# A change to a kernel

A Trainium2 kernel in raw Bass. Each change is traced through the code before it is run; then its result is given, and at the end why.

## The inputs

From the reference program:

~~~python
D_MODEL = 1024
BATCH = 1
SEQ = 512
DEPTH = 1
DEC_BATCH = 1
DEC_SEQ = 1024
PAST_LEN = 128
RMS_EPS = 1e-6
ATT_HEADS = 4
ATT_QK_DIM = 64
ATT_V_DIM = 2 * ATT_QK_DIM
ATT_WIDTH = ATT_HEADS * ATT_V_DIM
ROPE_DIM = ATT_QK_DIM // 4
ROPE_THETA = 500000.0
Q_BLOCK = 128
SSM_HEADS = 8
SSM_HEAD_DIM = 64
SSM_WIDTH = SSM_HEADS * SSM_HEAD_DIM
SSM_GROUPS = 2
SSM_STATE = 128
CONV_WIDTH = 5
CHUNK = 128
DT_MIN = 0.001
DT_MAX = 0.1
MIX_WIDTH = ATT_WIDTH + SSM_WIDTH
Q_COLS = ATT_HEADS * 2 * ATT_QK_DIM
K_COLS = ATT_HEADS * 2 * ATT_QK_DIM
V_COLS = ATT_WIDTH
Z_COLS = SSM_WIDTH
XBC_COLS = SSM_WIDTH + 2 * SSM_GROUPS * SSM_STATE
DT_COLS = 2 * SSM_HEADS
IN_COLS = Q_COLS + K_COLS + V_COLS + Z_COLS + XBC_COLS + DT_COLS
IN_SPLITS = (Q_COLS, Q_COLS + K_COLS, Q_COLS + K_COLS + V_COLS,
             Q_COLS + K_COLS + V_COLS + Z_COLS,
             Q_COLS + K_COLS + V_COLS + Z_COLS + XBC_COLS)
N_EXPERTS = 16
EXPERT_FF = 1024
CAPACITY_FACTOR = 2
~~~

The reference program's inputs, by name, type and shape:

~~~text
x_prompt: float32 [1, 512, 1024]
x_sample: float32 [1, 1024, 1024]
norm1_g: float32 [1, 1024]
w_in: float32 [1, 1024, 3088]
lam_qk: float32 [1, 4, 64]
attn_sub_g: float32 [1, 128]
conv_w: float32 [1, 5, 1024]
conv_b: float32 [1, 1024]
dt_bias: float32 [1, 2, 8]
a_log: float32 [1, 2, 8]
d_skip: float32 [1, 8]
ssm_norm_g: float32 [1, 512]
w_out: float32 [1, 1024, 1024]
norm2_g: float32 [1, 1024]
w_router: float32 [1, 1024, 16]
w_gate: float32 [1, 16, 1024, 1024]
w_up: float32 [1, 16, 1024, 1024]
w_down: float32 [1, 16, 1024, 1024]
final_g: float32 [1024]
~~~

## The kernel

This version passes the check below. Parts that the changes do not touch are left out, as marked.

~~~python
from contextlib import ExitStack
import concourse.bass as bass
from concourse import mybir
ALU = mybir.AluOpType
ACT = mybir.ActivationFunctionType
AX = mybir.AxisListType
F32 = mybir.dt.float32
F32R = mybir.dt.float32r
BF16 = mybir.dt.bfloat16
U32 = mybir.dt.uint32
P = 128
D = 1024
KT = D // P
CW = 256
BLK = 512
# ... lines 16 to 27 left out
NT = 12
CONV_AT = (3, 5, 7, 9, 11, 13, 15, 17)
CHOOSE_AT = (0, 0, 1, 1, 2, 4, 6, 8, 10, 12, 16, 18, 19, 20, 21, 22)
FIRST_CHUNK = {0: 0, 1: 12, 2: 28}
# ... lines 32 to 43 left out
CST = {n: (i * P, i * P + P) for i, n in enumerate(("ident", "cum_f", "cum_b", "neg_f", "neg_b", "rot", "ones"))}
NCST = P * len(CST)
class Order:
    def __init__(self, engine, sem):
        self.engine, self.sem, self.n = engine, sem, 0
    def step(self, ins):
        self.n += 1
        ins.then_inc(self.sem, 1)
    def wait(self):
        self.engine.wait_ge(self.sem, self.n)
    def link(self, ins):
        self.step(ins)
        self.wait()
def hybrid_encoder(nc, x, w_in, w_out, w_moe, params, consts, rope, gains, y):
# ... lines 58 to 60 left out
    def at(name, kb, shape, dt=F32):
        return nc.alloc_sbuf_tensor_at(name, shape, dt, offset=base + int(kb * KB) // 32 * 32)
    def sem(name):
        return ctx.enter_context(nc.semaphore(name))
    with ctx:
        wraw = at("wraw", 0, [P, 2, KT * CW])
        whi = at("whi", 16, [P, 2, KT, CW], F32R)
        wlo = at("wlo", 32, [P, 2, KT, CW], F32R)
# ... lines 69 to 76 left out
        conv_acc = [at("conv_acc0", S0, [P, 1024]), at("conv_acc1", S0 + 16, [P, 1024])]
        cos_t = at("cos_t", S0 + 4, [P, BLK])
        sin_t = at("sin_t", S0 + 6, [P, BLK])
# ... lines 80 to 85 stand in the diff
                for s in range(2)]
        wgtT = at("wgtT", S0 + 16, [P, 2, 1024])
        oatt = at("oatt", S0, [P, 8, 512])
# ... lines 89 to 106 left out
        x0 = at("x0", S0, [P, 8, CW])
# ... lines 108 to 111 left out
        x2 = at("x2", 128, [P, 8, D])
        h2 = at("h2", S0, [P, 4, D])
        h2T = at("h2T", 84, [P, 2, KT, P])
        gain2 = at("gain2", 92, [P, D])
# ... lines 116 to 121 left out
        xe_s = at("xe_s", 48, [P, D])
        xe_p = at("xe_p", 52, [64, D])
        xe_h = at("xe_h", 52, [P, D // 2])
# ... lines 125 to 130 left out
        ye_s = at("ye_s", 88, [P, D])
        ye_p = at("ye_p", 92, [64, D])
        tp = at("tp", 96, [64, 2, 2 * CW])
        whi_x = at("whi_x", 128, [P, 2, KT, CW], F32R)
        wlo_x = at("wlo_x", 144, [P, 2, KT, CW], F32R)
        wraw_x = at("wraw_x", S0, [P, 2, KT * CW])
        old = (MOE_CHUNK % 2, 1 - MOE_CHUNK % 2)
        moe_raw = [wraw[:, old[0], :], wraw[:, old[1], :], wraw_x[:, 0, :], wraw_x[:, 1, :]]
# ... lines 139 to 142 left out
        fin = at("fin", 100, [P, 7, D])
        fix_p = at("fix_p", S0 + 20, [64, D])
        gain = at("gain", 184.5, [P, D])
        junk = at("junk", 188.5, [P, D], BF16)
# ... lines 147 to 150 left out
        small = at("small", o, [P, 8, NT])
# ... lines 152 to 181 left out
        mark2 = at("mark2", o + 4.7, [1, 16])
# ... lines 183 to 189 left out
        h2_dram = nc.dram_tensor("h2_scratch", (NT * P, D), F32).ap()
        h2_halves = h2_dram.rearrange("r (h d) -> (r h) d", h=2)
        acc_dram = nc.dram_tensor("acc_scratch", (NT * P, D), F32).ap()
# ... lines 193 to 198 left out
        ident = c("ident")
        fixed_in = sem("fixed_in")
        gain_in = sem("gain_in")
# ... lines 202 to 207 left out
        xin_in = [sem("xin_in0"), sem("xin_in1")]
# ... lines 209 to 242 left out
                                                            sem("h2_turned"), sem("h2T_out"))
        rows_out = [sem(f"rows_out{i}") for i in range(4)]
# ... lines 245 to 252 stand in the diff
        first_turn, first_hi, first_lo = sem("first_turn"), sem("first_hi"), sem("first_lo")
        tile_done, red_done, silu_done, hm_done = sem("tile_done"), sem("red_done"), sem("silu_done"), sem("hm_done")
# ... lines 255 to 263 left out
        block = ctx.enter_context(nc.Block())
        def place(b, m):
# ... lines 266 to 271 stand in the diff
            return {0: 0, 1: TPB, 2: 0}[b]
        def chunk_used(eng, g):
            if g < 0:
                return
            for s in (1, 0):
                if g >= FIRST_OUT_CHUNK[s] and (s == 1 or g < FIRST_CHUNK[2]):
                    nt = SEQS[s][1]
                    done = 4 * SEQS[0][1] if s else 0
                    eng.wait_ge(op_done, done + nt * (g - FIRST_OUT_CHUNK[s] + 1))
                    return
            b = max(b for b in range(3) if g >= FIRST_CHUNK[b])
            j = g - FIRST_CHUNK[b]
            eng.wait_ge(col_done, NM * b + (2 * j + 2 if j < NCH - 1 else NM))
# ... lines 285 to 309 left out
        def final_tile(n):
            if n < 11:
                return fin[:, n % 7, :]
            return moe_raw[0][:, 0:D]
# ... lines 314 to 317 left out
        def chunk_split(eng, e, j):
            eng.wait_ge(w_lo_done, e * ECH + MOE_CHUNK + j + 1)
# ... lines 320 to 324 left out
        def att_part(nt, jo, i):
            half = i % 2 if jo == 0 else 0
            return pb[out_banks(nt, jo, i)[0]][:, CW * half:CW * half + CW]
        def ssm_part(nt, jo, i, g):
            return pb[out_banks(nt, jo, i)[1]][:, CW * g:CW * g + CW]
# ... lines 330 to 349 left out
        def phase(eng, n, but=None):
            for s in (phase_act, phase_dve, phase_pool):
                if s is not but:
# ... lines 353 to 360 stand in the diff
                    sp.wait_ge(w_lo_done, g - 1)
                sp.dma_start(wraw[:, g % 2, :], src).then_inc(raw_in[g % 2], 16)
            def swap_rows(s, b, m):
                i = m % 2
                if m == 8 and b != 1:
                    sp.wait_ge(tmp_clear, s + 1)
                if m < 10 and b:
                    sp.wait_ge(z_out[i], 16 * 2 * b)
                if m >= 10:
                    sp.wait_ge(rot_out, NR * b + m - 9)
                sp.wait_ge(col_out, NM * b + m + 1)
                for r in (0, 64):
# ... lines 373 to 390 stand in the diff
                    if j == 2:
                        phase(sp, 7 * s + 3)
                        nt = SEQS[s][1]
                        for cc in range(nt):
                            k, ch = 8 * s + cc, nt - 1 - cc
                            if cc >= 2:
                                sp.wait_ge(z_used, k - 1)
                            sp.dma_start(zin[:, k % 2, :].rearrange("p (j l) -> p j l", j=4),
                                         z_dram[blocks[ch // TPB]][:, :, (ch % TPB) * P:(ch % TPB + 1) * P]
                                         ).then_inc(z_in[k % 2], 16)
                    load(FIRST_OUT_CHUNK[s] + j, w_out[j])
            load(MOE_CHUNK, w_moe[0])
            load(MOE_CHUNK + 1, w_moe[1])
            phase(sp, 13)
            for i in (2, 3):
                sp.dma_start(moe_raw[i], w_moe[i]).then_inc(moe_raw_in[i][0], 16)
            def load_moe(e, j):
                sp.wait_ge(w_lo_done, e * ECH + (MOE_CHUNK + j + 1))
                i = ECH * ((j + 4) // ECH) + moe_src[(j + 4) % ECH]
                sp.dma_start(moe_raw[j % 4], w_moe[bass.ds(e * ECH + i, 1), :, :].rearrange("a p n -> (a p) n")
                             ).then_inc(moe_raw_in[j % 4][0], 16)
            def load_final(n):
                if n == 7:
                    sp.wait_ge(y_out, 16 * 4)
                if n >= 6:
                    sp.wait_ge(fss, squared(n - 6))
                sp.dma_start(final_tile(n), acc_dram[final_rows(n), :]).then_inc(y_in[n % 6], 16)
            def store_final(n):
                sp.wait_ge(fy, n + 1)
                sp.dma_start(y[final_rows(n), :], final_tile(n)).then_inc(y_out, 16)
            with sp.Fori(0, LATE) as e:
                for j in range(ECH):
                    load_moe(e, j)
            for j in range(ECH):
                load_moe(LATE, j)
                if j == 5:
                    sp.wait_ge(scattered, LATE + 1)
# ... lines 428 to 430 left out
            for j in range(ECH - 4):
                chunk_split(sp, last, j)
                sp.dma_start(moe_raw[j % 4], w_moe[last * ECH + moe_src[j + 4]]).then_inc(moe_raw_in[j % 4][0], 16)
                if j < 4:
                    store_final(j)
                if j == 5:
                    sp.wait_ge(scattered, last + 1)
                if j >= 5:
                    load_final(j - 1)
            chunk_split(sp, last, 8)
            for n in range(7, NT):
                load_final(n)
            sp.wait_ge(fix_out, 16)
            for n in range(4, NT):
                store_final(n)
            sp.wait_ge(end_out, 32)
        @block.gpsimd
# ... lines 448 to 459 stand in the diff
                if s:
                    phase(pool, ph, phase_pool)
                for b in blocks:
# ... lines 463 to 471 stand in the diff
                        for t in (TPB, TPB + 1):
                            load_tile(t)
                    for at_, m in enumerate(ORDER):
                        if b == 0 and at_ in (10, 22):
                            load_tile(6 if at_ == 10 else 7)
# ... lines 477 to 513 left out
                for d in range(2):
                    own.step(pool.tensor_copy(
                        a_dir[:, d, 0:16 * nt].rearrange("p (t n) -> p t n", n=16)[:, :, 8 * d:8 * d + 8],
                        dts[:, 6, 0:16 * nt].rearrange("p (t n) -> p t n", n=16)[:, :, 8 * d:8 * d + 8]))
                own.step(pool.tensor_copy(ident_r[:, :], ident))
                own.step(pool.tensor_copy(neg_r[:, :], c("neg_b")))
# ... lines 520 to 573 left out
                pool.dma_start(gain2[:, :], gains[1]).then_inc(gain_in, 16)
# ... lines 575 to 635 left out
            pool.dma_start(gain[:, :], gains[2]).then_inc(gain_in, 16)
# ... lines 637 to 660 left out
        def _(act):
            own = Order(act, own_act)
            tables = []
            ended = []
            def split(g):
                act.wait_ge(raw_in[g % 2], 16 * (g // 2 + 1))
                chunk_used(act, g - 2)
# ... lines 668 to 675 stand in the diff
            def tokens_hi(t, parts=(0, 1)):
                toks = slice(t % TPB * P, t % TPB * P + P)
                for q in parts:
                    act.wait_ge(h_turned, 2 * t + q + 1)
                    act.activation(ht_hi[:, 4 * q:4 * q + 4, toks],
                                   turn_bank(t, q).rearrange("p (k n) -> p k n", k=4), ACT.Copy
                                   ).then_inc(ht_hi_done, 1)
            def end():
# ... lines 684 to 686 left out
                act.activation(mark[0:1, 4:5], mark[0:1, 5:6], ACT.Copy).then_inc(phase_act, 1)
            def use_table(function):
                tables.append(function)
                act.activation(mark2[0:1, len(tables):len(tables) + 1], mark2[0:1, 0:1], function)
            def squares(act, s, a):
                t0, nt = SEQS[s][0:2]
                h, i = (4 * a) // nt, (4 * a) % nt
                act.wait_ge(o_scaled, t0 + a + 1)
                if t0 + a:
# ... lines 696 to 709 stand in the diff
            first_split(slice(KT // 2, KT)).then_inc(w_hi_done, 1)
            tokens_hi(0)
            tokens_hi(1)
            rms(2)
            rms(3)
            for s, (t0, nt, blocks, cap) in enumerate(SEQS):
# ... lines 716 to 719 left out
                def k_hi(h, halves):
                    if h >= 2:
                        act.wait_ge(sc_done, 2 * (4 * t0 + nt * (h - 1)))
                    for c_ in halves:
                        act.activation(khl[64 * c_:64 * c_ + 64, h % 2, c_, 0:L], kT[64 * c_:64 * c_ + 64, h, 0:L], ACT.Copy
                                       ).then_inc(khi_done, 1)
                def q_hi(a, pieces):
# ... lines 727 to 729 left out
                    for c_, half in pieces:
                        act.activation(qhl[64 * half:64 * half + 64, a % 2, c_, :],
                                       qT[64 * c_:64 * c_ + 64, h, i * P:i * P + BLK], ACT.Copy
                                       ).then_inc(qhi_done, 1)
                for b in blocks:
                    if b == 0:
                        tokens_hi(2)
                        tokens_hi(3)
                        act.wait_ge(fixed_in, 32)
                        act.wait_ge(own_dve, 9)
                        act.activation(lamt[:, 2:4], lamt[:, 0:2], ACT.Exp).then_inc(own_act, 1)
                        act.activation(stat[:, 0, :], p_("a_log"), ACT.Exp).then_inc(own_act, 1)
                        own.n = 4
                    elif b == 1:
                        tokens_hi(6)
                        tokens_hi(7)
                    else:
                        tokens_hi(10)
                        tokens_hi(11)
                    for at_, m in enumerate(ORDER):
                        n = place(b, m)
                        if at_ % 2 == 0 and at_ < 24:
                            split(FIRST_CHUNK[b] + at_ // 2 + 1)
# ... lines 753 to 757 left out
                        if b == 0 and at_ == 2:
                            act.wait_ge(dt_in, 16)
                            act.activation(w_dt[:, :, 0:16], w_dt_raw[:, :, :], ACT.Copy).then_inc(dt_hi_done, 1)
# ... lines 761 to 777 left out
                        if m < 8:
                            ins = act.activation(xbc[:, m, 2 + tok:2 + tok + BLK], src, ACT.Copy)
                        elif m == DT:
                            r = NR * b + 12
                            act.wait_ge(rot_out, r - 1)
                            ins = act.activation(stage[0:32, r % 2, :], src[0:32, :], ACT.Copy)
                        elif m < 20:
# ... lines 785 to 787 left out
                            ins = act.activation(stage[:, r % 2, :], src, ACT.Copy, scale=0.125 if m < 12 else 1.0)
# ... lines 789 to 803 left out
                for u in range(4 * nt + 2):
                    U = 4 * t0 + u
                    if u < 4 * nt:
                        sl = prob[s][u % 2]
                        for c_ in range(2):
# ... lines 809 to 811 left out
                            act.activation(sl[:, c_, 0:L], psum[:, 1024 * c_:1024 * c_ + L], ACT.Exp,
                                           bias=ostat[:, 0, 2 * (u % 2) + c_:2 * (u % 2) + c_ + 1],
                                           accum_out=ostat[:, 1, 2 * (u % 2) + c_:2 * (u % 2) + c_ + 1]
# ... lines 815 to 817 left out
                    if u >= 2:
# ... lines 819 to 823 left out
                        act.activation(wgtT[:, w % 2, 0:L], psum[:, 2048:2048 + L], ACT.Copy).then_inc(wt_out, 1)
# ... lines 825 to 841 left out
                for i in range(nt):
                    act.wait_ge(ot_done, t0 + i + 1)
                    act.activation(qT[:, :, i * P:(i + 1) * P], pb[4 + i % 2][:, :].rearrange("p (h n) -> p h n", h=4),
                                   ACT.Copy, scale=lamt[:, 8:9]).then_inc(ot_out, 1)
                    if i == nt // 2 - 1:
                        act.wait_ge(dt_v, 4 * s + 4)
                        act.activation(dts[:, 8, 0:16 * nt], dts[:, 3, 0:16 * nt], ACT.Exp).then_inc(own_act, 1)
# ... lines 849 to 888 left out
                for n4 in range(4 * nt):
# ... lines 890 to 893 left out
                    for k in range(4):
                        if n4 == (3 * k + 2 if s else 4 * k + 8):
                            if s == 0:
                                act.wait_ge(yh_done, 4 * (k + 1))
                            act.activation(mix_hi[:, mix_at[k], 0:L], qT[:, k, 0:L], ACT.Copy).then_inc(mix_hi_done, 1)
# ... lines 899 to 914 left out
                for q in range(2 * nh):
                    g, hf = q // nh, q % nh
                    for i in range(2):
                        act.activation(sq[s][q // 2][:, 2 * (q % 2) + i, :], xbc[:, 2 * g + i, 2 + hf * BLK:2 + (hf + 1) * BLK],
                                       ACT.Square).then_inc(sq_done, 1)
# ... lines 920 to 925 left out
                act.activation(sums[0:64 * nh, :], pb[6][0:64 * nh, :], ACT.Copy).then_inc(roots_ready, 1)
# ... lines 927 to 933 left out
                for i in range(nt + 2):
# ... lines 935 to 943 left out
                    if i < nt:
# ... lines 945 to 950 left out
                        act.activation(small[:, 2, i:i + 1], small[:, 1, i:i + 1], ACT.Sqrt).then_inc(rms2_done, 1)
# ... lines 952 to 972 left out
            def turned_out(n, pairs):
                for kk in pairs:
                    act.wait_ge(xturn, n * 4 + kk + 1)
                    act.activation(depth_pair(kk, slice(0, TOK)), turned(kk), ACT.Copy).then_inc(xhi_done, 1)
            def final_square(n):
# ... lines 978 to 991 left out
                act.activation(junk[0:src.shape[0], 0:src.shape[1]], src, ACT.Square, accum_out=out).then_inc(fss, 1)
# ... lines 993 to 995 left out
            def final_stage(e, j):
# ... lines 997 to 999 left out
                if (e, j) == (LATE, 9):
                    roots(1, small[:, 1, 0:4], small[:, 2, 0:4])
                if (e, j) == (LATE + 1, 9):
                    act.wait_ge(fms, 2)
                    act.activation(small[0:64, 6, 1:2], small[0:64, 5, 1:2], ACT.Sqrt)
                    roots(2, small[:, 1, 4:6], small[:, 2, 4:6])
                    for n in (6, 7, 8):
                        final_square(n)
                    roots(3, small[:, 1, 6:9], small[:, 2, 6:9])
            def expert(e, last, unrolled=True):
                act.activation(mark2[0:1, 15:16], mark2[0:1, 0:1], ACT.Silu)
                for j in range(ECH):
                    if not (last and j >= ECH - 2):
# ... lines 1013 to 1016 left out
                        act.activation(moe_hi[i % 4], moe_raw[i % 4].rearrange("p (k n) -> p k n", k=KT), ACT.Copy
# ... lines 1018 to 1023 left out
                    if j in (2, 4, 6, 7):
                        f0 = j - 2 if j < 7 else 6
                        for ft in range(2):
                            act.wait_ge(hm_done, e * 8 + 2 + f0 + ft + 1)
                            act.activation(hid[:, f0 + ft, 0:TOK], hm[:, ft, :], ACT.Copy).then_inc(hhi_done, 1)
# ... lines 1029 to 1032 left out
                    if j in (9, 11) and last:
                        half = (j - 9) // 2
                        act.wait_ge(tile_done, e * TILES + 2 + 16 + (2 if half == 0 else 3))
                        act.activation(tp[:, half, :], down_banks(half)[1][64:P, :], ACT.Copy).then_inc(tp_done, 1)
                        if half == 0:
                            for n in (9, 10, 11):
                                final_square(n)
                            roots(4, small[:, 1, 9:NT], small[:, 2, 9:NT])
                            final_square(13)
                            final_square(14)
                        else:
                            final_square(15)
                            roots(5, small[0:64, 5, 5:6], small[0:64, 6, 5:6])
                            final_square(16)
                            roots(6, small[:, 5, 3:4], small[:, 6, 3:4])
                    elif j in (9, 11):
# ... lines 1049 to 1053 left out
                        act.activation(tp[:, half, :], bank_p[64:P, :], ACT.Copy).then_inc(tp_done, 1)
                        act.activation(ye_s[:, half * BLK:(half + 1) * BLK], bank_s, ACT.Copy,
# ... lines 1056 to 1058 left out
            for q in range(2):
                act.wait_ge(xturn, 2 * q + 2)
                act.activation(first_depths(q, slice(P, TOK)), first_banks(q, slice(P, TOK)), ACT.Copy
# ... lines 1062 to 1067 left out
        def _(dve):
            own = Order(dve, own_dve)
            tt, ts, stt = dve.tensor_tensor, dve.tensor_scalar, dve.scalar_tensor_tensor
            def split(g):
                dve.wait_ge(w_hi_done, g + 1)
                tt(wlo[:, g % 2, :, :], wraw[:, g % 2, :].rearrange("p (k n) -> p k n", k=KT),
# ... lines 1074 to 1076 left out
            def normed(t):
                dve.wait_ge(ss_done, t + 1)
                ts(small[:, 1, t:t + 1], small[:, 0, t:t + 1], 1.0 / D, EPS, ALU.mult, ALU.add).then_inc(ms_done, 1)
# ... lines 1080 to 1087 stand in the diff
                    dve.wait_ge(ht_hi_done, token_step(t, q))
                    at_ = (slice(None), slice(4 * q, 4 * q + 4), slice(t % TPB * P, t % TPB * P + P))
                    tt(ht_lo[at_], turn_bank(t, q).rearrange("p (k n) -> p k n", k=4),
# ... lines 1091 to 1097 left out
            def chosen(s):
# ... lines 1099 to 1103 left out
                own.step(dve.tensor_copy(vb, topv[second, cols][:, ::-1]))
                own.link(dve.tensor_copy(topf[:, cols], topi[:, cols]))
                own.step(tt(m, va, vb, ALU.is_ge))
                rows = (1.0, 2.0)[s]
                own.step(ts(fb, topf[second, cols][:, ::-1], rows, rows * (SEQS[s][0] * P + SEQS[s][1] * P // 2),
                            ALU.mult, ALU.add))
                own.link(ts(fa, fa, rows, rows * SEQS[s][0] * P, ALU.mult, ALU.add))
                own.step(tt(va, va, vb, ALU.max))
                own.link(tt(fa, fa, fb, ALU.subtract))
                own.link(tt(fa, fa, m, ALU.mult))
                if s:
                    own.step(stt(out=half_m[:, 64:P], in0=fa, scalar=1.0, in1=fb, op0=ALU.add, op1=ALU.add))
                    own.link(tt(half_m[:, 0:64], fa, fb, ALU.add))
                else:
                    own.link(tt(fa, fa, fb, ALU.add))
            own.link(dve.memset(mark[0:1, :], 0.0))
            def first_split(ks):
                return tt(wlo[:, 0, ks, :], wraw[:, 0, :].rearrange("p (k n) -> p k n", k=KT)[:, ks, :],
                          whi[:, 0, ks, :].bitcast(F32), ALU.subtract)
            normed(0)
            dve.wait_ge(own_act, 2)
            own.step(first_split(slice(0, KT // 2)))
            normed(1)
            tokens_lo(0)
            dve.wait_ge(w_hi_done, 1)
            first_split(slice(KT // 2, KT)).then_inc(w_lo_done, 1)
            tokens_lo(1)
            normed(2)
            normed(3)
            def lambdas():
                dve.wait_ge(fixed_in, 32)
                lam4 = p_("lam").rearrange("p (i j) -> p i j", i=4)
                own.step(tt(conv_acc[0][:, 0:64], lam4[:, 0, :], lam4[:, 1, :], ALU.mult))
                own.link(tt(conv_acc[0][:, 64:128], lam4[:, 2, :], lam4[:, 3, :], ALU.mult))
                own.step(dve.tensor_reduce(lamt[:, 0:2], conv_acc[0][:, 0:128].rearrange("p (i j) -> p i j", i=2),
                                           AX.X, ALU.add))
                own.step(ts(lamt[:, 8:9], p_("sub_g"), 1.0 - LAM_INIT, None, ALU.mult))
                own.step(dve.tensor_reduce(lamt[:, 10:11], c("rot"), AX.X, ALU.add))
                dve.wait_ge(own_act, 4)
                own.wait()
                own.link(tt(lamt[:, 4:5], lamt[:, 2:3], lamt[:, 3:4], ALU.subtract))
                own.link(ts(lamt[:, 6:7], lamt[:, 4:5], LAM_INIT, -1.0, ALU.add, ALU.mult))
                own.link(ts(stat[:, 1, :], stat[:, 0, :], -1.0, None, ALU.mult))
            def selectors():
                own.step(dve.tensor_reduce(head_sel[:, :], ident.rearrange("p (j h) -> p h j", h=4), AX.X, ALU.add))
                own.link(dve.tensor_reduce(row_sel[:, :].rearrange("p (b c) -> p b c", b=2),
                                           ident.rearrange("p (b i c) -> p b c i", b=2, i=2), AX.X, ALU.add))
                own.step(ts(minus_row[:, :], row_sel[:, :], -1.0, None, ALU.mult))
# ... lines 1152 to 1154 left out
            for s, (t0, nt, blocks, cap) in enumerate(SEQS):
# ... lines 1156 to 1159 left out
                for b in blocks:
# ... lines 1161 to 1165 left out
                    if b == blocks[0]:
                        dve.memset(tmp[:, :, :], 0.0).then_inc(tmp_clear, 1)
                        own.step(dve.memset(xbc[:, :, 0:2], 0.0))
# ... lines 1169 to 1178 left out
                    def second_step(m):
                        r = NR * b + min(m - 8, 12)
                        st, bank = stage[:, r % 2, :], pb[4 + r % 2]
                        if m < 16:
                            dve.wait_ge(col_out, NM * b + m + 1)
                            own.step(tt((qT if m < 12 else kT)[:, (m - 8) % 4, tok:tok + BLK], st, cos_t[:, :], ALU.mult))
# ... lines 1185 to 1196 left out
                    for at_, m in enumerate(ORDER):
                        if at_ % 2 and at_ < 24:
                            split(FIRST_CHUNK[b] + at_ // 2 + 1)
# ... lines 1200 to 1404 left out
                def combined(cc):
# ... lines 1406 to 1408 left out
                    for jj in range(4):
                        own.step(stt(out=xbc[:, jj, tk], in0=xbc[:, jj, tk], scalar=p_("d_skip", jj),
# ... lines 1411 to 1445 left out
                for k in range(4, KT):
                    dve.wait_ge(mix_hi_done, KT * s + k + 1)
                    stt(out=mix_lo[:, mix_at[k], 0:L], in0=xbc[:, k - 4, 2:2 + L], scalar=p_("ssm_g", k - 4),
# ... lines 1449 to 1459 left out
                def residual(jo, i):
# ... lines 1461 to 1466 left out
                    a = x2[:, i, jo * CW:(jo + 1) * CW]
# ... lines 1468 to 1471 left out
                    stt(out=a, in0=ssm_part(nt, jo, i, 0), scalar=dts[:, 2, 2 * i:2 * i + 1], in1=a,
                        op0=ALU.mult, op1=ALU.add).then_inc(part_out, 1)
                    dve.wait_ge(part_out, n + 2)
                    stt(out=a, in0=ssm_part(nt, jo, i, 1), scalar=dts[:, 2, 2 * i + 1:2 * i + 2], in1=a,
                        op0=ALU.mult, op1=ALU.add).then_inc(part_out, 1)
                for jo in range(3):
                    for i in range(nt):
                        residual(jo, i)
                        if i == 0:
# ... lines 1481 to 1487 stand in the diff
                    if i == 0:
                        split(FIRST_OUT_CHUNK[s] + 4)
                    if s and i == 2:
                        dve.wait_ge(rt_p, 2)
                        own.step(dve.tensor_copy(gate_s[:, :], pb[5][:, 0:NE]))
                        own.link(dve.tensor_copy(idx_s[:, :], pb[5][:, 16:16 + NE]))
                        dve.tensor_copy(gi_s[:, :], idx_s[:, 0:1]).then_inc(idx_ready, 1)
                    if i >= 1:
# ... lines 1496 to 1498 left out
                        own.link(dve.reciprocal(small[:, 3, j:j + 1], small[:, 2, j:j + 1]))
# ... lines 1500 to 1502 left out
                        stt(out=h2[:, t % 4, :], in0=x2[:, j, :], scalar=small[:, 3, j:j + 1], in1=gain2[:, :],
                            op0=ALU.mult, op1=ALU.mult).then_inc(h2_done, 1)
                    if i < nt:
                        dve.wait_ge(ss2_done, t0 + i + 1)
                        ts(small[:, 1, i:i + 1], small[:, 0, i:i + 1], 1.0 / D, EPS, ALU.mult, ALU.add
# ... lines 1508 to 1521 left out
                own.step(dve.memset(aff[:, :, :, NE:32], 0.0))
# ... lines 1523 to 1541 left out
                own.step(dve.tensor_copy(gate_p[:, :], pb[5][0:64, 0:NE]))
# ... lines 1543 to 1562 left out
            def mean_squares(a, b):
                ts(small[:, 1, a:b], small[:, 0, a:b], 1.0 / D, EPS, ALU.mult, ALU.add).then_inc(fms, 1)
            def roots_in(n, a, b):
                dve.wait_ge(frms, n)
                own.link(dve.reciprocal(small[:, 3, a:b], small[:, 2, a:b]))
# ... lines 1568 to 1570 left out
            def final_stage(e, j):
# ... lines 1572 to 1579 left out
                if (e, j) == (LATE + 1, 9):
# ... lines 1581 to 1586 left out
                    stt(out=fix_p[:, :], in0=fix_p[:, :], scalar=small[0:64, 7, 1:2],
                        in1=gain[0:64, :], op0=ALU.mult, op1=ALU.mult).then_inc(fixed, 1)
# ... lines 1589 to 1605 left out
            def expert(e, last, unrolled=True):
                for j in range(ECH):
# ... lines 1608 to 1652 left out
                    if j in (9, 11) and last:
                        half = (j - 9) // 2
                        if half == 0:
# ... lines 1656 to 1667 left out
                            own.step(ts(small[:, 5, 2:3], small[:, 4, 2:3], 1.0 / D, EPS, ALU.mult, ALU.add))
                            own.link(ts(small[0:64, 5, 4:5], small[0:64, 4, 4:5], 1.0 / D, EPS, ALU.mult, ALU.add))
                        else:
                            end_half(e, 1, 1)
                            end_half(e, 1, 0)
                            for n, (rows, a, col) in enumerate(((64, xe_p, 5), (P, xe_s, 3))):
                                dve.wait_ge(fss, squared(15 + n))
                                stt(out=small[0:rows, 5, col:col + 1], in0=small[0:rows, 4, col:col + 1],
                                    scalar=1.0 / D, in1=small[0:rows, 5, col - 1:col], op0=ALU.mult, op1=ALU.add
                                    ).then_inc(fms, 1)
                                dve.wait_ge(frms, 5 + n)
                                own.link(dve.reciprocal(small[0:rows, 7, col:col + 1], small[0:rows, 6, col:col + 1]))
                                stt(out=a[0:rows, :], in0=a[0:rows, :], scalar=small[0:rows, 7, col:col + 1],
                                    in1=gain[0:rows, :], op0=ALU.mult, op1=ALU.mult).then_inc(end_done, 1)
# ... lines 1682 to 1696 left out
            split(MOE_CHUNK + 1)
            for q in range(2):
                dve.wait_ge(xhi_done, 2 * q + 2)
# ... lines 1700 to 1712 stand in the diff
                return mm(out, wl, xh, start=False, stop=final, **kw)
            def turn_tokens(t):
                pe.wait_ge(hn_done, t + 1)
                if t >= 2:
                    pe.wait_ge(ht_lo_done, token_step(t - 2, 1))
                if t == 5:
                    pe.wait_ge(rot_out, NR - 1)
                for q in range(2):
# ... lines 1721 to 1727 stand in the diff
                if m == DT:
                    for k in ks:
                        mm(bank[0:32, :], w_dt[:, k, :], ht_hi[:, k, :], start=(k == 0), stop=False)
                        last = mm(bank[0:32, :], w_dt[:, k, :], ht_lo[:, k, :], start=False, stop=(k == KT - 1))
                    return last
                g = FIRST_CHUNK[b] + m // 2
# ... lines 1734 to 1738 left out
            for s, (t0, nt, blocks, cap) in enumerate(SEQS):
                ph = 7 * s
                L = nt * P
                for b in blocks:
                    def column_tile(m, toks, ks=range(KT)):
                        return projection_column(b, m, toks, ks)
                    early, late = slice(0, BLK // 2), slice(BLK // 2, BLK)
# ... lines 1746 to 1749 left out
                    if b:
                        pe.wait_ge(w_lo_done, FIRST_CHUNK[b] + 1)
                    if b == 1:
                        pe.wait_ge(ht_lo_done, token_step(5, 0))
                        pe.wait_ge(col_out, NM * b - 3)
                        column_tile(0, early, first)
                        pe.wait_ge(col_out, NM * b - 2)
                        pe.wait_ge(rot_out, NR * b)
                        column_tile(1, early, first)
                        turn_tokens(6)
                        pe.wait_ge(ht_lo_done, token_step(5, 1))
                        column_tile(0, early, second)
                        turn_tokens(7)
                        column_tile(1, early, second)
                    elif b == 2:
                        turn_tokens(10)
                        phase(pe, ph)
                        turn_tokens(11)
                    else:
                        pe.wait_ge(own_dve, 3)
                        pe.wait_ge(ht_lo_done, 4)
# ... lines 1771 to 1779 stand in the diff
                        r = NR * b + min(m - 8, 12)
                        pe.wait_ge(col_out, place(b, m) + 1)
                        for i in range(TPB):
                            at_ = slice(i * P, (i + 1) * P)
                            if m == DT:
                                last = pe.transpose(tile_bank(b, m)[:, 32 * i:32 * i + 32], stage[0:32, r % 2, at_],
                                                    ident[0:32, 0:32])
                            else:
                                if i == 0:
                                    pe.wait_ge(rot_out, r - 1)
                                last = pe.transpose(pb[4 + r % 2][:, at_], stage[:, r % 2, at_], ident)
                        last.then_inc(turn_done, 1)
                    for m in range(22):
                        n = place(b, m)
                        if m % 2 == 0:
                            pe.wait_ge(w_lo_done, FIRST_CHUNK[b] + m // 2 + 1)
                        if n >= 4:
                            pe.wait_ge(col_out, n - 3)
                        column_tile(m, late if m < 2 else slice(0, BLK)).then_inc(col_done, 1)
# ... lines 1799 to 1806 left out
                    column_tile(DT, slice(0, BLK)).then_inc(col_done, 1)
                    pe.wait_ge(w_lo_done, FIRST_CHUNK[b] + NCH)
                    if b == 0:
                        pe.wait_ge(col_out, place(b, 22) - 3)
                    column_tile(22, slice(0, BLK), first)
# ... lines 1812 to 1814 left out
                    column_tile(23, slice(0, BLK), first).then_inc(halves_done, 1)
                    column_tile(22, slice(0, BLK), second).then_inc(col_done, 1)
                    column_tile(23, slice(0, BLK), second).then_inc(col_done, 1)
                pe.wait_ge(col_out, NM * (b + 1) - 2)
                pe.wait_ge(rot_out, NR * (b + 1))
                for u in range(4 * nt + 3):
# ... lines 1821 to 1839 left out
                    if 2 <= u <= 4 * nt + 1:
# ... lines 1841 to 1844 left out
                        for kk in range(nt):
                            last = pe.transpose(psum[:, 2048 + kk * P:2048 + (kk + 1) * P],
                                                prob[s][w % 2][:, 0, kk * P:(kk + 1) * P], ident)
# ... lines 1848 to 2030 left out
                for i in range(nt + 3):
                    if i < nt:
                        project(3, i)
                    if s and i == 1:
                        pe.wait_ge(part_out, 12 * t0 + 9 * nt)
                        pe.transpose(pb[5][:, 0:NE], topv[0:NE, 0:P], ident[0:NE, 0:NE])
                        pe.transpose(pb[5][:, 16:16 + NE], topf[0:NE, 0:P], ident[0:NE, 0:NE]).then_inc(rt_p, 1)
# ... lines 2038 to 2059 left out
                if s == 0:
                    pe.wait_ge(w_lo_done, FIRST_CHUNK[2] + 1)
# ... lines 2062 to 2076 left out
            pe.transpose(pb[5][:, 16:16 + NE], half_m[0:NE, :], ident[0:NE, 0:NE]).then_inc(rt_p, 1)
            phase(pe, 14)
            def turn(n, pairs):
                pe.wait_ge(xs_in, n * 16 + 16)
                pe.wait_ge(xp_in, n * 16 + 16)
                for kk in pairs:
# ... lines 2083 to 2088 left out
                    pe.transpose(pair_out(bank), xe_h[:, kk * P:(kk + 1) * P], ident).then_inc(xturn, 1)
# ... lines 2090 to 2148 left out
def _shape_constants():
    import numpy as np
    i = np.arange(128)
    ident = np.eye(128, dtype=np.float32)
# ... lines 2153 to 2167 left out
    consts = np.concatenate([ident, cum_f, cum_b, (1 - cum_f) * big, (1 - cum_b) * big, rot,
                             np.ones((128, 128), np.float32)], 1).astype(np.float32)
    return consts, np.stack([cos, sin])
def kernel(x_prompt, x_sample, norm1_g, w_in, lam_qk, attn_sub_g, conv_w, conv_b, dt_bias, a_log, d_skip, ssm_norm_g,
# ... lines 2172 to 2176 left out
    A = np.asarray
# ... lines 2178 to 2193 left out
    gains = np.stack([np.broadcast_to(A(g).reshape(1, -1), (128, 1024)) for g in (norm1_g, norm2_g, final_g)])
    consts, rope = _shape_constants()
# ... lines 2196 to 2206 left out
~~~

## The check

Each version is built for the chip and then run in the instruction-level simulator with its race detector on. The run must end, and the outputs must be finite and agree with the reference within bounds. A version can fail by a data race, a semaphore race, a deadlock, NaN or inf, wrong values, a read of memory that it has not written, or a refusal by the build. The simulator fills memory that was never written with NaN and refuses most reads of bytes that still belong to an earlier tile.

## Change 1, to the kernel above

~~~diff
--- before.py
+++ after.py
@@ -80,6 +80,7 @@
         stage = at("stage", S0 + 8, [P, 2, BLK])
         tmp = at("tmp", S0 + 12, [P, 2, BLK])
         xin = at("xin", S0 + 16, [P, 2, D])
+        xin_late = at("xin_late", 96, [P, 2, D])
         khl = at("khl", 48, [P, 2, 2, 1024], F32R)
         qhl = at("qhl", 64, [P, 2, 4, BLK], F32R)
         prob = [[at(f"prob{s}{i}", 16 + 16 * i + 8 * (1 - FIRST_OUT_CHUNK[s] % 2), [P, 2, 1024]) for i in range(2)]
@@ -245,8 +246,7 @@
         lg_done = sem("lg_done")
         rt_v, rt_p = sem("rt_v"), sem("rt_p")
         own_dve, own_act, own_pool = sem("own_dve"), sem("own_act"), sem("own_pool")
-        ident_in = sem("ident_in")
-        half_in = sem("half_in")
+        x0_first, first_in, x1_first = sem("x0_first"), sem("first_in"), sem("x1_first")
         idx_ready, cur_ready = sem("idx_ready"), sem("cur_ready")
         xs_in, xp_in = sem("xs_in"), sem("xp_in")
         xturn, xhi_done, xlo_done = sem("xturn"), sem("xhi_done"), sem("xlo_done")
@@ -266,6 +266,13 @@
             return NM * b + ORDER.index(m)
         def tile_bank(b, m):
             return pb[6 + m % 2 if b and m in (22, 23) else place(b, m) % 4]
+        def x_rows(t):
+            return (xin_late if t in (2, 3) else xin)[:, t % 2, :]
+        def x_landed(eng, t):
+            if t < 2:
+                eng.wait_ge((x0_first, x1_first)[t], 16)
+            else:
+                eng.wait_ge(xin_in[t % 2], 16 * (t // 2))
         def token_step(t, q):
             return 8 + 2 * q + (t - 4) + 1 if t in (4, 5) else 2 * t + q + 1
         def block_tile(b):
@@ -353,8 +360,11 @@
                     eng.wait_ge(s, n)
         @block.sync
         def _(sp):
-            sp.dma_start(ident, consts[:, 0:P]).then_inc(ident_in, 16)
-            sp.dma_start(wraw[:, 0, 0:KT * CW // 2], w_in[0][:, 0:KT * CW // 2]).then_inc(half_in, 16)
+            sp.dma_start(xin[:, 0, :], x[0:P, :]).then_inc(x0_first, 16)
+            sp.dma_start(ident, consts[:, 0:P]).then_inc(first_in, 16)
+            sp.dma_start(wraw[:, 0, 0:KT * CW // 2], w_in[0][:, 0:KT * CW // 2]).then_inc(first_in, 16)
+            sp.dma_start(gain[:, :], gains[0]).then_inc(first_in, 16)
+            sp.dma_start(xin[:, 1, :], x[P:2 * P, :]).then_inc(x1_first, 16)
             sp.dma_start(wraw[:, 0, KT * CW // 2:], w_in[0][:, KT * CW // 2:]).then_inc(raw_in[0], 16)
             def load(g, src):
                 if g >= 2:
@@ -373,18 +383,16 @@
                     for a in (0, 8):
                         sp.dma_start(tmp[r + a:r + a + 8, i, :], stage[r + 8 - a:r + 16 - a, (NR * b + m) % 2, :]
                                      ).then_inc(swapped[i], 16)
-            sp.wait_ge(xin_in[1], 16)
             for s, (_, _, blocks, _) in enumerate(SEQS):
                 for b in blocks:
                     for j in range(NCH):
                         for m in {7: (8,), 8: (9, 10), 9: (11, 12), 10: (13, 14), 11: (15,)}.get(j, ()):
                             swap_rows(s, b, m)
-                        if b == 0 and j == 0:
+                        if b or j:
+                            load(FIRST_CHUNK[b] + j, w_in[j])
+                        if b == 0 and j == 1:
                             sp.dma_start(cst[:, P:NCST], consts[:, P:NCST]).then_inc(fixed_in, 16)
                             sp.dma_start(par[:, :], params).then_inc(fixed_in, 16)
-                        else:
-                            load(FIRST_CHUNK[b] + j, w_in[j])
-                        if b == 0 and j == 1:
                             sp.dma_start(w_dt_raw[:, :, :], w_in[NCH].rearrange("p (k n) -> p k n", k=KT)[:, :, CW - 16:CW]
                                          ).then_inc(dt_in, 16)
                 for j in range(4):
@@ -448,12 +456,12 @@
         def _(pool):
             own = Order(pool, own_pool)
             def load_tile(t):
-                if t >= 2:
+                if t >= 4:
                     pool.wait_ge(h_turned, 2 * (t - 1))
-                pool.dma_start(xin[:, t % 2, :], x[t * P:(t + 1) * P, :]).then_inc(xin_in[t % 2], 16)
-            load_tile(0)
-            pool.dma_start(gain[:, :], gains[0]).then_inc(gain_in, 16)
-            load_tile(1)
+                pool.dma_start(x_rows(t), x[t * P:(t + 1) * P, :]).then_inc(xin_in[t % 2], 16)
+            pool.wait_ge(first_in, 48)
+            load_tile(2)
+            load_tile(3)
             for s, (t0, nt, blocks, cap) in enumerate(SEQS):
                 ph = 7 * s
                 L = nt * P
@@ -463,9 +471,6 @@
                     if b:
                         pool.wait_ge(rot_out, NR * b)
                     c0 = block_tile(b) * P
-                    if b == 0:
-                        load_tile(2)
-                        load_tile(3)
                     pool.dma_start(cos_t[:, :], rope[0][:, c0:c0 + BLK]).then_inc(rope_in, 16)
                     pool.dma_start(sin_t[:, :], rope[1][:, c0:c0 + BLK]).then_inc(rope_in, 16)
                     if b == 0:
@@ -668,8 +673,8 @@
                 act.activation(whi[:, g % 2, :, :], wraw[:, g % 2, :].rearrange("p (k n) -> p k n", k=KT), ACT.Copy
                                ).then_inc(w_hi_done, 1)
             def rms(t):
-                act.wait_ge(xin_in[t % 2], 16 * (t // 2 + 1))
-                act.activation(junk[:, :], xin[:, t % 2, :], ACT.Square, accum_out=small[:, 0, t:t + 1]
+                x_landed(act, t)
+                act.activation(junk[:, :], x_rows(t), ACT.Square, accum_out=small[:, 0, t:t + 1]
                                ).then_inc(ss_done, 1)
                 act.wait_ge(ms_done, t + 1)
                 act.activation(small[:, 2, t:t + 1], small[:, 1, t:t + 1], ACT.Sqrt).then_inc(rms_done, 1)
@@ -696,14 +701,13 @@
                     act.wait_ge(o_summed, t0 + a)
                 act.activation(osq[:, :].rearrange("p (t n) -> p t n", t=4), oatt[:, i:i + 4, h * P:(h + 1) * P],
                                ACT.Square).then_inc(o_squared, 1)
-            act.wait_ge(ident_in, 16)
-            own.link(act.activation(mark2[0:1, 0:1], ident[0:1, 0:1], ACT.Copy))
             use_table(ACT.Sqrt)
+            own.n = 1
             def first_split(ks):
                 return act.activation(whi[:, 0, ks, :], wraw[:, 0, :].rearrange("p (k n) -> p k n", k=KT)[:, ks, :],
                                       ACT.Copy)
             rms(0)
-            act.wait_ge(half_in, 16)
+            act.wait_ge(first_in, 48)
             own.step(first_split(slice(0, KT // 2)))
             rms(1)
             act.wait_ge(raw_in[0], 16)
@@ -1080,8 +1084,8 @@
                 dve.wait_ge(rms_done, t + 1)
                 own.link(dve.reciprocal(small[:, 3, t:t + 1], small[:, 2, t:t + 1]))
                 if t == 0:
-                    dve.wait_ge(gain_in, 16)
-                stt(out=xin[:, t % 2, :], in0=xin[:, t % 2, :], scalar=small[:, 3, t:t + 1], in1=gain[:, :],
+                    dve.wait_ge(first_in, 48)
+                stt(out=x_rows(t), in0=x_rows(t), scalar=small[:, 3, t:t + 1], in1=gain[:, :],
                     op0=ALU.mult, op1=ALU.mult).then_inc(hn_done, 1)
             def tokens_lo(t, parts=(0, 1)):
                 for q in parts:
@@ -1481,7 +1485,7 @@
                             split(FIRST_OUT_CHUNK[s] + jo + 1)
                         if s == 0 and jo == 1 and i in (2, 5):
                             normed(8 if i == 2 else 9)
-                dve.wait_ge(gain_in, 16 * (s + 2))
+                dve.wait_ge(gain_in, 16 * (s + 1))
                 for i in range(nt + 1):
                     if i < nt:
                         residual(3, i)
@@ -1700,13 +1704,13 @@
                 first_low(q, slice(P, TOK)).then_inc(xlo_done, 2)
             with dve.Fori(0, LATE) as e:
                 expert(e, False, False)
-            dve.wait_ge(gain_in, 16 * 4)
+            dve.wait_ge(gain_in, 16 * 3)
             expert(LATE, False)
             expert(NE - 1, True)
         @block.tensor
         def _(pe):
             mm = pe.matmul
-            pe.wait_ge(ident_in, 16)
+            pe.wait_ge(first_in, 48)
             def split3(out, wh, wl, xh, xl, first, final, **kw):
                 mm(out, wh, xh, start=first, stop=False, **kw)
                 mm(out, wh, xl, start=False, stop=False, **kw)
@@ -1721,7 +1725,7 @@
                     for i in range(4):
                         k = 4 * q + i
                         last = pe.transpose(turn_bank(t, q)[:, i * P:(i + 1) * P],
-                                            xin[:, t % 2, k * P:(k + 1) * P], ident)
+                                            x_rows(t)[:, k * P:(k + 1) * P], ident)
                     last.then_inc(h_turned, 1)
             def projection_column(b, m, toks, ks=range(KT)):
                 bank = tile_bank(b, m)
@@ -1771,9 +1775,9 @@
                         column_tile(0, early, first)
                         pe.wait_ge(w_lo_done, 1)
                         column_tile(0, early, second)
-                        column_tile(1, early)
                         turn_tokens(2)
                         turn_tokens(3)
+                        column_tile(1, early)
                     pe.wait_ge(ht_lo_done, 2 * TPB * (b + 1))
                     pe.wait_ge(fixed_in, 32)
                     def second_step(m):
~~~

### Trace

1. The hunks in order.
 - New `xin_late` at 96, [P, 2, D] fp32, 8 KiB per partition.
 - `ident_in` and `half_in` go; `x0_first`, `first_in`, `x1_first` come.
 - New helpers `x_rows` and `x_landed`.
 - SP now opens with x tile 0, ident, half of chunk 0, `gain`, x tile 1 and the other half. Its wait on `xin_in[1]` goes, and the constants move to j == 1.
 - Pool loads only tiles 2 and up. Tiles 2 and 3 go to `xin_late` after `first_in` 48. The in-block loads of 2 and 3 and the first `gain_in` DMA go.
 - ACT: `rms` uses the helpers; the `ident_in` wait and the linked copy into `mark2[0:1, 0:1]` go, and `own.n = 1` comes. The wait before the first split becomes `first_in` 48.
 - DVE: `normed` uses `x_rows` and `first_in`; the later `gain_in` targets drop by 16.
 - PE: waits `first_in` 48 and transposes from `x_rows(t)`; `column_tile(1, early)` follows both turns.

2. `first_in` is raised by three DMAs, 16 each, and every wait asks for 48, the full sum. The Trainium skill states that a partial count does not tell which bytes have landed; no partial count is used here. `x0_first` and `x1_first` have one DMA each and are awaited at 16. That is sound even though the DMAs finish in any order.

3. Does the tile count still match? Tile 2 takes `xin_in[0]` to 16, and `x_landed` asks 16 * (2 // 2) = 16. Tile 4 takes it to 32 and asks 32; tile 10 takes it to 80 and asks 80. Tile 3 on `xin_in[1]` asks 16, tile 11 asks 80. Tile 4 is issued after `h_turned` 6, so tile 2 has landed and been turned; two loads never fill one wait. The counts agree.

4. Does tile 4 overwrite live data? Slot 0 of `xin` now held tile 0 last, and `h_turned` >= 6 covers tiles 0 to 2. Tile 5 waits for 8, which covers tile 1. That closes the slot reuse.

5. What lies under `xin_late`, 96 to 104 KiB? The printed tiles there are `tp` and `fin`, used at the end. The projection buffers of lines 69 to 76 are left out, so an overlap with one cannot be told. Products of the projection depend on the late columns, behind `pe.wait_ge(ht_lo_done, 2 * TPB * (b + 1))`, hence behind the turns of tiles 2 and 3. The printed lines show no clash.

6. The gain counts: the remaining Pool DMAs on `gain_in` are `gain2` once per sequence and the final `gain`, so 16, 32, 48. The waits are 16 * (s + 1) = 16, 32, and 16 * 3 = 48. `gains[0]` itself is covered by `first_in` 48 in `normed(0)`. Consistent.

7. SP: chunk 0 arrives by the two halves, the first under `first_in`, the second under `raw_in[0]`. At j == 0 nothing is loaded; at j == 1 `load(1, ...)` has g < 2 and no wait, then constants and `w_dt_raw` follow. `fixed_in` still totals 32 and `dt_in` 16. No load was lost.

8. PE: moving `column_tile(1, early)` behind the turns removes no wait; column 0 and the `w_lo_done` 1 wait still precede it. The turns wait on `hn_done` 3 and 4, from DVE code that needs no column. `turn_bank` is left out, and the order change alone shows no conflict.

9. ACT's opening. The removed lines were `act.wait_ge(ident_in, 16)` and `own.link(act.activation(mark2[0:1, 0:1], ident[0:1, 0:1], ACT.Copy))`. The next line, `use_table(ACT.Sqrt)`, issues `act.activation(mark2[0:1, 1:2], mark2[0:1, 0:1], function)`. Its input is the very element the removed copy wrote.

10. Does another line write `mark2[0:1, 0:1]` first? DVE's `own.link(dve.memset(mark[0:1, :], 0.0))` names `mark`, not `mark2`. No printed line writes element 0 of `mark2`; `use_table` writes only elements 1 and up. The call is the first ACT instruction shown and carries no wait, so even a hidden write on another engine would not be ordered before it. The read meets unwritten bytes, NaN in the simulator. Later `use_table` calls and the Silu primer read the same element.

11. Does `own.n = 1` replace the lost increment? `step` does both `self.n += 1` and `ins.then_inc(self.sem, 1)`; the assignment does only the former. `use_table` has no `then_inc`. So `own_act` is 0 after it, and 1 after `own.step(first_split(slice(0, KT // 2)))`, where it was 2 before the change.

12. DVE after `normed(0)` runs `dve.wait_ge(own_act, 2)`. ACT next goes to `rms(1)`: Square, then `act.wait_ge(ms_done, 2)`. That increment comes from `normed(1)`, which DVE issues after its `own_act` wait. The next printed `own_act` increments are the Exp pair, far behind `rms(1)` on ACT. So ACT waits for DVE and DVE for ACT, on every schedule. Even past that point the total would be 3 against the 4 awaited in `lambdas`.

13. Two certain faults stand. The unwritten `mark2` read is ACT's first printed instruction and depends on nothing; the cycle closes only after x tile 0, the first weights and two tile statistics have passed. The check counts a read of unwritten memory as a failure, so that one should be met first. If the simulator let that scratch NaN by, the run would end in the deadlock of step 12. The forecast is a read of never-written memory, with deadlock next in line.

Verdict before the run: it reads memory that it has not written, or goes out of bounds (chance of passing: 3 in 100).

### Result

The version read memory that it had not written, or went out of bounds.

~~~text
RuntimeError: Attempt to read data for sbuf tensor mark2_163 (id: 120) accessed memory that's uninitialized
~~~

## Trying a fix

Steps 9 and 10 found this: the message's `mark2_163` is `mark2`, whose element 0 `use_table(ACT.Sqrt)` reads unwritten. Step 11's lost `own_act` increment stands too. The repair tried here uses a written source, an ordered copy and that increment; `mark`, filled by DVE without inputs, supplies the source.

~~~diff
--- before.py
+++ after.py
@@ -702,6 +702,7 @@
                 act.activation(osq[:, :].rearrange("p (t n) -> p t n", t=4), oatt[:, i:i + 4, h * P:(h + 1) * P],
                                ACT.Square).then_inc(o_squared, 1)
+            act.wait_ge(own_dve, 1)
+            own.link(act.activation(mark2[0:1, 0:1], mark[0:1, 5:6], ACT.Copy))
             use_table(ACT.Sqrt)
-            own.n = 1
             def first_split(ks):
                 return act.activation(whi[:, 0, ks, :], wraw[:, 0, :].rearrange("p (k n) -> p k n", k=KT)[:, ks, :],
@@ -1121,5 +1122,5 @@
                 else:
                     own.link(tt(fa, fa, fb, ALU.add))
-            own.link(dve.memset(mark[0:1, :], 0.0))
+            own.link(dve.memset(mark[0:1, :], 1.0))
             def first_split(ks):
                 return tt(wlo[:, 0, ks, :], wraw[:, 0, :].rearrange("p (k n) -> p k n", k=KT)[:, ks, :],
~~~

The copy writes element 0 before any table primer reads it, with the former value 1.0, and its link raises `own_act` to 1, so the first split makes 2 and the Exp pair 4. DVE's memset waits for nothing printed, and `own_dve` counts stay. Risks: a left-out line that needs `mark` to be zero, an overlap under `xin_late`, or a `turn_bank` conflict from the moved column. A pass is more likely than not. Chance of passing: 84 in 100.

The patched version passed the check.

The run confirms that the read of `mark2` and the hang behind it are gone together (simulator only, not run on a chip). The patch cures both: the element is written ahead of its readers, and `own_act` reaches 2 and 4 again. It gives up a start of ACT without any wait, but the wait is on DVE's memset, not on a DMA. The change of the memset value to 1.0 was not tested alone. No other printed place needed mending for the check to pass.

## Why change 1 failed

The deciding rule is the checker's: no read of unwritten memory. Before the change, `act.wait_ge(ident_in, 16)` and the linked copy protected the table primer: the copy had landed input, and `own.link` held ACT until the element was written.

The second fault has its own rule, from the code of `Order`: a wait counts only increments that instructions give, and `own.n = 1` moves the Python count alone.

On a chip the read alone looks harmless: it supplies a table primer whose result no printed line reads (not run). The failing version would still hang there, by the code: ACT's `rms(1)` needs `ms_done` 2 from `normed(1)`, which DVE reaches only after `own_act` 2 (not run).

The trace in hindsight. The forecast before the first run was right. Steps 9 and 10 decided it. The deadlock of steps 11 and 12 holds in the code but was not reached, since the read stopped the run first. Steps 5 and 8 left doubts that rested on left-out lines; the patched version passes with `xin_late` and the moved `column_tile(1, early)` unchanged, so neither fails the check.

To carry over. When an instruction is deleted, list both the bytes it wrote and the semaphore increments it gave, and find who still reads or awaits each. Setting a Python counter such as `own.n` raises no semaphore.
